# A change to a kernel

A Trainium2 kernel in raw Bass. Each change is traced through the code before it is run; then its result is given, and at the end why.

## The inputs

From the reference program:

~~~python
D_MODEL = 1024
BATCH = 1
SEQ = 256
DEPTH = 2
DEC_BATCH = 8
DEC_SEQ = 4
PAST_LEN = 256
PAGE_SIZE = 128
N_HEADS = 8
HEAD_DIM = D_MODEL // N_HEADS
IDX_HEADS = 8
IDX_DIM = 64
IDX_TOPK = 256
IDX_QBLOCK = 64
ATTN_SCALE = HEAD_DIM ** -0.5
ATTN_SPLITS = (N_HEADS * HEAD_DIM,
               2 * N_HEADS * HEAD_DIM,
               3 * N_HEADS * HEAD_DIM,
               3 * N_HEADS * HEAD_DIM + IDX_HEADS * IDX_DIM,
               3 * N_HEADS * HEAD_DIM + IDX_HEADS * IDX_DIM + IDX_DIM)
ATTN_IN = 3 * N_HEADS * HEAD_DIM + IDX_HEADS * IDX_DIM + IDX_DIM + IDX_HEADS
GM_CHUNK = 128
GM_WIDTH = D_MODEL
GM_GROUPS = 8
GM_GROUP_DIM = GM_WIDTH // GM_GROUPS
D_FF = 2816
N_EXPERTS = 8
TOP_K_EXPERTS = 2
D_FF_EXPERT = 3584
N_ATTN_LAYERS = (DEPTH + 1) // 2
N_GMLP_LAYERS = DEPTH // 2
EPS = 1e-6
NEG = -1e30
kernel_name = 'dsa_gmlp_hybrid_step'
~~~

The reference program's inputs, by name, type and shape:

~~~text
x_prompt: float32 [1, 256, 1024]
x_sample: float32 [8, 4, 1024]
cache_k: float32 [1, 20, 128, 8, 128]
cache_v: float32 [1, 20, 128, 8, 128]
cache_kidx: float32 [1, 20, 128, 64]
page_table: int32 [8, 2]
norm_mix: float32 [2, 1024]
norm_ffn: float32 [2, 1024]
attn_w_in: float32 [1, 1024, 3656]
attn_g_q: float32 [1, 128]
attn_g_k: float32 [1, 128]
attn_g_kidx: float32 [1, 64]
attn_w_out: float32 [1, 1024, 1024]
gm_w_in: float32 [1, 1024, 2048]
gm_ln_g: float32 [1, 1024]
gm_ln_b: float32 [1, 1024]
gm_w_s: float32 [1, 8, 128, 128]
gm_b_s: float32 [1, 8, 128]
gm_w_out: float32 [1, 1024, 1024]
ffn_w_gate: float32 [1, 1024, 2816]
ffn_w_up: float32 [1, 1024, 2816]
ffn_w_down: float32 [1, 2816, 1024]
moe_w_router: float32 [1, 1024, 8]
moe_w_gate: float32 [1, 8, 1024, 3584]
moe_w_up: float32 [1, 8, 1024, 3584]
moe_w_down: float32 [1, 8, 3584, 1024]
~~~

## The kernel

This version passes the check below. Parts that the changes do not touch are left out, as marked.

~~~python
import itertools
from contextlib import ExitStack
import concourse.bass as bass
from concourse import mybir
from concourse.alu_op_type import AluOpType as ALU
F32 = mybir.dt.float32
F32R = mybir.dt.float32r
I32 = mybir.dt.int32
ACT = mybir.ActivationFunctionType
AX = mybir.AxisListType
P = 128
D = 1024
# ... lines 13 to 15 left out
NS = NSEQ * TS
T = NP + NS
ROWS = [P, P, NS]
H, HD = 8, 128
# ... lines 20 to 26 left out
E = 8
CH = 512
NCH = DFE // CH
SLOT = KD * CH
RING = 7
# ... lines 32 to 36 left out
MAXBLK = (T + P - 1) // P
ITEMS = E * MAXBLK
# ... lines 39 to 43 left out
GATE, UP, DOWN = range(3)
# ... lines 45 to 54 left out
U0 = 2 * RING
class Bank:
    def __init__(self, banks, full, freed):
        self.banks, self.full_sem, self.freed_sem = banks, full, freed
# ... lines 59 to 62 left out
    def ap(self, name):
        return self.banks[self.index[name] % len(self.banks)]
    def full(self, name):
        return self.full_sem, self.index[name] + 1
    def freed(self, name):
        n = self.index[name]
        who = self.order[n]
        return self.freed_sem[who], self.order[:n + 1].count(who)
# ... lines 71 to 77 left out
def build(nc, a, out):
    ctx = ExitStack()
    def sem(name):
        return ctx.enter_context(nc.semaphore(name))
    def sb(name, shape, dt=F32, stack=None):
        return (stack or ctx).enter_context(nc.sbuf_tensor(name, shape, dt))
    def both(name, shape, stack=None):
        with ExitStack() as under:
            bits12 = sb(name + "_r", shape, F32R, stack=under)
        return sb(name, shape, stack=stack), bits12
# ... lines 88 to 101 left out
    iota = sb("iota", [P, P])
# ... lines 103 to 192 left out
    moe = ExitStack()
    wqh = sb("wqh", [P, NH, HALF], F32R, stack=moe)
    assert NH * HALF >= 2 * KD * T + 1024
    htok = sb("htok", [P, 5, D], F32R, stack=moe)
    sel = sb("sel", [P, 3, E], stack=moe)
    slot_of = sb("slot_of", [P, 3, ITEMS + 1], stack=moe)
    comb = sb("comb", [P, 3, ITEMS + 1], stack=moe)
    cnt_i = sb("cnt_i", [1, 1], I32, stack=moe)
    pick = sb("pick", [P, 3, P], F32R, stack=moe)
# ... lines 202 to 208 stand in the diff
    lg = sb("lg", [P, 3, 2 * E], stack=route)
    wk = sb("wk", [P, 3, 2 * E], stack=route)
    r8 = sb("r8", [P, 3, 8], stack=route)
    l8 = sb("l8", [P, 3, 8], stack=route)
    ex = sb("ex", [P, 3, E], stack=route)
    cden = sb("cden", [P, 3, 4], stack=route)
    pos = sb("pos", [P, 3, E], stack=route)
    cnt = sb("cnt", [P, 8], stack=route)
    route.close()
    heTl = sb("heTl", [P, CH], F32R, stack=moe)
    he = sb("he", [P, CH], stack=moe)
    xtok = sb("xtok", [P, 3, D], stack=moe)
    router_only = ExitStack()
    uT = sb("uT", [P, KD, T], stack=router_only)
    squares = sb("squares", [P, 3, CH], stack=router_only)
    wr = sb("wr", [P, KD, E], stack=router_only)
    wrg = sb("wrg", [P, KD, E], stack=router_only)
# ... lines 226 to 234 stand in the diff
    A = Bank(banks[0:6], a_full, {"act": a_act, "dve": a_dve})
    B = Bank(banks[6:8], b_full, {"act": b_act, "dve": b_dve})
    w_in = [sem(f"w_in{i}") for i in range(RING)]
    x_in = [sem(f"x_in{i}") for i in range(3)]
    par_in, pt_in, kip_in, gm_in, wr_in, ws_in = (sem(n) for n in
        ("par_in", "pt_in", "kip_in", "gm_in", "wr_in", "ws_in"))
    const, zeros, chain, achain, pchain = (sem(n) for n in ("const", "zeros", "chain", "achain", "pchain"))
    sq_act, sq_dve, root, h_ready = (sem(n) for n in ("sq_act", "sq_dve", "root", "h_ready"))
    par_ok, kisq_ok, kiroot, kiT_ok, kip2_ok, kieps_ok = (sem(n) for n in ("par_ok", "kisq_ok", "kiroot", "kiT_ok", "kip2_ok", "kieps_ok"))
    hg_ready = sem("hg_ready")
    score_ok, masked, smask_ok, selw_ok = (sem(n) for n in ("score_ok", "masked", "smask_ok", "selw_ok"))
    qsq, qroot, qk_ok = (sem(n) for n in ("qsq", "qroot", "qk_ok"))
    neg_ok, exp_ok, p_ok = (sem(n) for n in ("neg_ok", "exp_ok", "p_ok"))
    kt_free, part_used = sem("kt_free"), sem("part_used")
    v_head, v_tail, v_used, o_used = (sem(n) for n in ("v_head", "v_tail", "v_used", "o_used"))
    pair_ok, stat_zero, stat_head = (sem(n) for n in ("pair_ok", "stat_zero", "stat_head"))
    stored, kv_stored = sem("stored"), sem("kv_stored")
    ln_ok, lnroot, ws_ok, wsS_ok = (sem(n) for n in ("ln_ok", "lnroot", "ws_ok", "wsS_ok"))
    mk_ok, mix_ok, ln_bad = (sem(n) for n in ("mk_ok", "mix_ok", "ln_bad"))
    moe_zero, neg_m1, ex_ok, sel_ok, items_ok = (sem(n) for n in ("moe_zero", "neg_m1", "ex_ok", "sel_ok", "items_ok"))
    d_head, d_tail, p_tail, d_used = (sem(n) for n in ("d_head", "d_tail", "p_tail", "d_used"))
    h_head, h_tail, hh_head, hh_tail = (sem(n) for n in ("h_head", "h_tail", "hh_head", "hh_tail"))
    q_head, q_tail, q_used = sem("q_head"), sem("q_tail"), sem("q_used")
    usq_ok, usum_ok, r_ok, rk_ok, silu_ok, prod_ok, gelu_ok = (sem(n) for n in
        ("usq_ok", "usum_ok", "r_ok", "rk_ok", "silu_ok", "prod_ok", "gelu_ok"))
    late_ok = sem("late_ok")
    ss_zero, ss_ok, ssum_ok, rroot, uT_ok, wrg_ok = (sem(n) for n in
# ... lines 262 to 267 stand in the diff
    SCORES = {3 + g: g for g in range(6)}
    NU = 6
    unit_tile = [0, 0, 1, 1, 1, 1]
# ... lines 271 to 296 left out
    for half in range(2):
# ... lines 298 to 300 left out
        for half in range(2):
# ... lines 302 to 337 left out
    for half in range(2):
# ... lines 339 to 358 left out
        for half in range(2):
# ... lines 360 to 381 left out
        last = min(4 * i + 3, NFB - 1)
        stream += [(("fg", i), A.full(("fg", last))), (("fu", i), A.full(("fu", last)))]
    for half in range(2):
        for part in range(3):
# ... lines 386 to 400 left out
    for half in range(2):
# ... lines 402 to 405 left out
    for half in range(2):
        for part in range(3):
            quarters += [(("fd", half, part), "rows", q) for q in range(min(8, NFB - 8 * part) // 2)]
    for half in range(2):
# ... lines 410 to 432 left out
    def of_pair(g, pg, e, part, bank=None):
# ... lines 434 to 447 left out
    def token_rows(m, low):
        if m < 2:
            return htok[:, 2 * low + m, :]
        return htok[NS * low:NS * low + NS, 4, :]
    def half_of(g, h, ring=ring):
        return ring[expert_slot(g)][:, HALF * h:HALF * h + HALF]
    def place(kind, c, h=1):
# ... lines 455 to 467 stand in the diff
    assert PER_ITEM % RING == 0 and HI % NH == 0
    x_prompt, x_sample = a["x_prompt"][0], a["x_sample"].rearrange("b t d -> (b t) d")
# ... lines 470 to 485 left out
    def _(sp):
        sp.dma_start(pt_i[0:1, :], a["page_table"].rearrange("(o b) n -> o (b n)", o=1)).then_inc(pt_in, 16)
        for m in range(1, 3):
            src = x_prompt[P * m:P * m + P, :] if m < 2 else x_sample
            sp.dma_start(xin[0:ROWS[m], m, :], src).then_inc(x_in[m], 16)
        for n, (name, _) in enumerate(stream):
# ... lines 492 to 505 left out
            if name == ("vp", 3):
                for group, pair, rows in (("v", o_v, tok), ("kt", o_k, ktok)):
                    for half in range(2):
                        sp.wait_ge(*A.freed((group, 2, half)))
                    for m in range(3):
                        sp.dma_start(rows_of(pair, m), rows[0:ROWS[m], m, :]).then_inc(kv_stored, 16)
# ... lines 512 to 522 left out
            elif name[0] in ("kp", "vp"):
                for j in range(2 * PAGES):
                    pg = sp.value_load(pt_i[0:1, 4 * name[1] + j:4 * name[1] + j + 1], min_val=0, max_val=n_pool - 1)
                    src = cache[name[0]][bass.ds(pg, 1), :, :].rearrange("o s c -> (o s) c")
                    sp.dma_start(ring[s][:, D * j:D * j + D], src).then_inc(got, 16)
# ... lines 528 to 555 left out
        for g, (kind, c) in enumerate(PRO + BODY):
            if g < RING:
                sp.wait_ge(*stream[N0 + g - RING][1])
            else:
                sp.wait_ge(q_tail, U0 + 2 * (g - RING + 1))
            expert_tile(c // NCH, g, kind, c % NCH)
        sp.wait_ge(items_ok, 1)
        last_item = sp.value_load(cnt_i[0:1, 0:1], min_val=E - 1, max_val=ITEMS - 1)
        def expert_body(i, tiles):
            for t, (kind, c) in enumerate(tiles):
                g = len(PRO) + t
                sp.wait_ge(q_tail, i * HI + (U0 + 2 * (g - RING + 1)))
# ... lines 568 to 572 left out
    def _(pool):
        done = [0]
        def link(ins):
            done[0] += 1
            ins.then_inc(pchain, 1)
            pool.wait_ge(pchain, done[0])
# ... lines 579 to 582 left out
        def select(t, op, fill, base, pattern, cm):
            return nc.gpsimd.affine_select(out=t, in_=t, compare_op=op, fill=fill, base=base, pattern=pattern,
                                           channel_multiplier=cm)
# ... lines 586 to 604 left out
        nc.gpsimd.iota(iota[:], [[1, P]], base=0, channel_multiplier=0,
                       allow_small_or_imprecise_dtypes=True).then_inc(const, 1)
        memsets((pair_sel[:], 0.0))
        for part in range(2):
# ... lines 609 to 631 left out
        nc.gpsimd.memset(big_r[:, 2 * CH:6 * CH].bitcast(F32), 0.0).then_inc(stat_zero, 1)
        pool.wait_ge(*A.freed(("wst", 1)))
        select(wsT[:], ALU.is_ge, 0.0, 0, [[0, 8], [1, P]], -1).then_inc(ws_ok, 1)
# ... lines 635 to 640 stand in the diff
        last = nc.gpsimd.memset(htok[2 * NS:P, 4, :].bitcast(F32), 0.0)
        last.then_inc(moe_zero, 1)
        pool.wait_ge(items_ok, 1)
        for m in range(3):
            r = ROWS[m]
            for blk in range(1, MAXBLK):
# ... lines 647 to 655 stand in the diff
        done = [0]
        def link(ins):
            done[0] += 1
            ins.then_inc(achain, 1)
            act.wait_ge(achain, done[0])
        def copy(dst, src):
            return nc.scalar.activation(dst, src, ACT.Copy)
        def store(dst, src):
            nonlocal N_STORED
            N_STORED += 1
            act.dma_start(dst, src).then_inc(stored, 16)
        split = [0]
        def heads_before(stop):
            while split[0] < stop:
# ... lines 670 to 674 left out
                copy(its_heads(n), in_tile(n)).then_inc(d_head, 1)
                split[0] += 1
        def h_heads(ready, seen, src=hL):
# ... lines 678 to 684 stand in the diff
        act.dma_start(small[32:33, :], a["attn_g_q"]).then_inc(par_in, 16)
        act.dma_start(small[33:34, :], a["attn_g_k"]).then_inc(par_in, 16)
        act.dma_start(small[34:35, 0:ID], a["attn_g_kidx"]).then_inc(par_in, 16)
        act.dma_start(small[34:35, ID:P], a["attn_g_kidx"]).then_inc(par_in, 16)
        def raw_heads(n, name, chunks, dst):
            for m in chunks:
                act.wait_ge(*A.freed((name, m)))
                nc.scalar.activation(dst[:, m, :], xT[:, m, :], ACT.Copy, scale=gT[:, 8 * n + m:8 * n + m + 1])\
# ... lines 693 to 721 left out
        nc.scalar.activation(rt[:], B.ap("kissq")[:, 0:T], ACT.Sqrt, scale=1.0 / P).then_inc(b_act, 1)
        heads_before(3)
        for q in range(4):
            act.wait_ge(*A.full(("kipt", q)))
            copy(kipT[:, 4 * q:4 * q + 4, :], A.ap(("kipt", q))[:].rearrange("p (a s) -> p a s", a=4)).then_inc(a_act, 1)
        def take_indexer(n):
            if n == 0:
# ... lines 729 to 731 left out
                copy(kitok[0:NS, 2, :], kio[0:NS, 2, 0:ID]).then_inc(a_act, 1)
# ... lines 733 to 736 left out
            elif n in SCORES:
# ... lines 738 to 740 left out
                nc.scalar.activation(rl[:, g, :], A.ap(("is", g))[:], ACT.Relu, scale=ID ** -0.5).then_inc(a_act, 1)
        for n in range(17):
# ... lines 743 to 748 left out
            if n >= 1:
# ... lines 750 to 753 left out
                nc.scalar.activation(rt2[:, j % 2, :], B.ap(("qkn", j))[:, 0:T], ACT.Sqrt, bias=epst[:, 0:1],
                                     scale=1.0 / HD).then_inc(b_act, 1)
# ... lines 756 to 762 left out
        for m in range(3):
            act.wait_ge(*A.full(("v", m, 0)))
            copy(tok[0:ROWS[m], m, 0:CH], A.ap(("v", m, 0))[0:ROWS[m], :]).then_inc(a_act, 1)
        for m in range(3):
            act.wait_ge(*A.full(("kt", m, 0)))
            copy(ktok[0:ROWS[m], m, 0:CH], A.ap(("kt", m, 0))[0:ROWS[m], :]).then_inc(a_act, 1)
# ... lines 769 to 775 left out
        def take_kt(n):
# ... lines 777 to 779 left out
            copy(KT[:, n % 2, 0:4, :], A.ap(("ktr", n, 0))[:].rearrange("p (h s) -> p h s", h=4)).then_inc(a_act, 1)
        def value_head(n):
# ... lines 782 to 784 left out
            copy(value_heads(n), value_page(n)).then_inc(v_head, 1)
        def take_pair(i):
# ... lines 787 to 789 left out
            copy(so_sb[:, i % 2, 0:CH], A.ap(("ov", i, 0))[:]).then_inc(a_act, 1)
        take_kt(0)
        value_head(0)
        for b in range(NSEQ):
# ... lines 794 to 796 left out
            if 1 <= b <= NU:
# ... lines 798 to 801 left out
                copy(PT[:, u % 2, :], A.ap(("pt", u))[:]).then_inc(a_act, 1)
# ... lines 803 to 814 left out
        copy(stS, B.ap("st")[:]).then_inc(b_act, 1)
        act.wait_ge(*B.full("stn"))
        copy(stN, B.ap("stn")[0:NS, 0:H * NS]).then_inc(b_act, 1)
# ... lines 818 to 837 left out
        def hidden_head(f):
            act.wait_ge(prod_ok, f + 1)
            copy(hh[:, f, :], hhl[:, f, :]).then_inc(hh_head, 1)
# ... lines 841 to 865 left out
        act.dma_start(lng[:], a["gm_ln_g"][0:1, :].broadcast_to([P, D])).then_inc(gm_in, 16)
        act.dma_start(lnb[:], a["gm_ln_b"][0:1, :].broadcast_to([P, D])).then_inc(gm_in, 16)
# ... lines 868 to 873 left out
        nc.scalar.activation(rk[0:NS, 2:3], sums[0:NS, T + 2 * E:T + 2 * E + 1], ACT.Sqrt, bias=epst[0:NS, 0:1],
                             scale=1.0 / D)
        nc.scalar.activation(rt[:], sums[:, 0:T], ACT.Sqrt, bias=epst[:, 0:1], scale=1.0 / D).then_inc(b_act, 1)
        for half in range(2):
            heads_before(GV0 + QU * half + QU + WD)
            for m in range(3):
# ... lines 880 to 882 left out
                nc.scalar.activation(gv[0:r, m, CH * half:CH * half + CH], A.ap(("gv", m, half))[0:r, :], ACT.Gelu,
                                     scale=rk[0:r, m:m + 1]).then_inc(a_act, 1)
        for q in range(2):
            act.wait_ge(*A.full(("wst", q)))
            copy(wsT[:, 4 * q:4 * q + 4, :], A.ap(("wst", q))[:].rearrange("p (g i) -> p g i", g=4)).then_inc(a_act, 1)
# ... lines 888 to 902 left out
        def take_xtok(m, half):
            r = ROWS[m]
            copy(xtok[0:r, m, CH * half:CH * half + CH], A.ap(("xo", m, half))[0:r, :]).then_inc(a_act, 1)
        nc.scalar.activation(rtok[0:1, 3:4], epst[0:1, 0:1], ACT.Sqrt)
        act.wait_ge(ss_zero, 1)
        for m in range(KD):
            heads_before(min(GO0 + m + 1 + WD, GO0 + KD))
            act.wait_ge(*A.freed(("go", m)))
            nc.scalar.activation(uT[:, m, :], xT[:, m, :], ACT.Copy, scale=gT[:, 24 + m:25 + m]).then_inc(uT_ok, 1)
            if m == 5:
                for t in range(3):
                    act.wait_ge(*A.full(("xo", t, 0)))
                    half_squares(t, 0)
                    take_xtok(t, 0)
        for t in range(3):
            act.wait_ge(*A.full(("xo", t, 1)))
            half_squares(t, 1)
        act.wait_ge(ssum_ok, 1)
        nc.scalar.activation(rtok[:, 0:3], ss[:, 0, 0:3], ACT.Sqrt, bias=epst[:, 0:1], scale=1.0 / D).then_inc(rroot, 1)
# ... lines 922 to 925 left out
        for m in range(3):
            for half in range(2):
                act.wait_ge(*A.full(("ho", m, half)))
                r = ROWS[m]
                nc.scalar.activation(token_rows(m, 0)[:, CH * half:CH * half + CH], A.ap(("ho", m, half))[0:r, :], ACT.Copy,
                                     scale=rtok[0:r, m:m + 1]).then_inc(hoh_ok, 1)
        GA_BANK = [banks[7], banks[1]]
        def take_rows(n, bank, half):
            act.wait_ge(ro_full, n)
            copy(xgr[:, CH * half:CH * half + CH], bank[:]).then_inc(xgr_ok, 1)
        def take_gathered(bank, half):
            return copy(xgh[:, 4 * half:4 * half + 4, :], bank[:].rearrange("p (k s) -> p k s", k=4)).then_inc(xgh_ok, 1)
        def head(i, n):
            if n % 2 == 0:
                act.wait_ge(*arrival(i, n // 2))
            if n >= NH:
                act.wait_ge(q_used, i * HI + (U0 + n - NH + 1))
            copy(hi_buf(n), half_of(n // 2, n % 2)).then_inc(q_head, 1)
        def silu(i, c):
            nc.scalar.activation(he[:], banks[c % NCH % 2][:], ACT.Silu).then_inc(sg_ok, 1)
        def take_heT(i, c):
            act.wait_ge(t_full, i * NCH + (c + 1))
            copy(heTh[:], banks[6][:]).then_inc(heTh_ok, 1)
# ... lines 949 to 952 left out
        for half in range(2):
            take_rows(half + 1, banks[6 + half], half)
        for half in range(2):
            act.wait_ge(ga_full, half + 1)
            take_gathered(banks[6 + half], half)
        for m in range(3):
            act.wait_ge(neg_m1, m + 1)
            nc.scalar.activation(ex[0:ROWS[m], m, :], lg[0:ROWS[m], m, 0:E], ACT.Exp,
                                 bias=cden[0:ROWS[m], m, 0:1]).then_inc(ex_ok, 1)
        for n in range(NH, HPRO + 3):
            head(0, n)
            if n == HPRO:
                act.wait_ge(q_used, U0 + 2)
                silu(0, 0)
        act.wait_ge(items_ok, 1)
        last_item = act.value_load(cnt_i[0:1, 0:1], min_val=E - 1, max_val=ITEMS - 1)
        def act_body(i, tiles):
            halves = 2 * len(tiles)
            last = tiles is LAST
            for p in range(3, halves if last else halves + 3):
                head(i, HPRO + p)
                kind, c = BODY[p // 2 % PER_ITEM]
                if p < halves and tiles[p // 2][0] == DOWN and (p % 2 == 0 or tiles[p // 2] == LAST[-1] and last):
                    c = tiles[p // 2][1]
                    if c < NCH - 1 or not last or p % 2:
                        take_heT(i, c)
# ... lines 979 to 1005 stand in the diff
    def _(dve):
        v = nc.vector
        done = [0]
        def link(ins):
            done[0] += 1
            ins.then_inc(chain, 1)
            dve.wait_ge(chain, done[0])
        split, turned = [F0], [KD]
        def tails_before(stop):
            while split[0] < stop:
                n = split[0]
                dve.wait_ge(d_head, n + 1)
                v.tensor_tensor(in_tile(n, ring_r), in_tile(n), its_heads(n).bitcast(F32), ALU.subtract)\
                 .then_inc(d_tail, 1)
                split[0] += 1
        def h_tail_of(c):
            turned[0] += 1
            dve.wait_ge(h_head, turned[0])
            v.tensor_tensor(hL_r[:, c, :], hL[:, c, :], hT_r[:, c, :].bitcast(F32), ALU.subtract).then_inc(h_tail, 1)
        def raw_tail(n, m, heads):
            turned[0] += 1
            dve.wait_ge(h_head, turned[0])
            v.scalar_tensor_tensor(out=hL_r[:, m, :], in0=xT[:, m, :], scalar=gT[:, 8 * n + m:8 * n + m + 1],
                                   in1=heads[:, m, :].bitcast(F32), op0=ALU.mult, op1=ALU.subtract).then_inc(h_tail, 1)
            k = KD * (n - 1) + m
            dve.wait_ge(usq_ok, k + 1)
            if m == 0:
                v.tensor_copy(rt[:], usq[:, 0, :]).then_inc(usum_ok, 1)
# ... lines 1034 to 1040 stand in the diff
            dve.wait_ge(*A.full(("xt", c)))
            if c == 0:
                dve.wait_ge(*A.freed("par"))
            v.tensor_scalar(hE[:, c, :], A.ap(("xt", c))[:, 0:T], gT[:, c:c + 1], None, ALU.mult).then_inc(hg_ready, 1)
# ... lines 1045 to 1048 left out
        link(v.tensor_scalar(madd_t[:], vmask[:], 1.0, -NEG, ALU.subtract, ALU.mult))
# ... lines 1050 to 1068 left out
        for c in range(KD):
            v.tensor_tensor(hN[:, c, :], hE[:, c, :], rt[:], ALU.mult).then_inc(h_ready, 1)
# ... lines 1071 to 1073 left out
        v.scalar_tensor_tensor(out=kiT[:], in0=A.ap("ki")[:, 0:T], scalar=gT[:, 34:35], in1=rt[:],
                               op0=ALU.mult, op1=ALU.mult).then_inc(a_dve, 1)
        dve.wait_ge(*A.full("wi"))
        v.tensor_scalar(wi[:], A.ap("wi")[:, 0:2 * IH].rearrange("p (m h) -> p m h", m=2), IH ** -0.5, None, ALU.mult)
        v.tensor_scalar(wiT[:], A.ap("wi")[0:IH, 64:64 + NS], IH ** -0.5, None, ALU.mult).then_inc(a_dve, 1)
        dve.wait_ge(*A.freed("wi"))
        for c in range(KD):
            dve.wait_ge(h_head, c + 1)
            v.tensor_tensor(hE_r[:, c, :], hN[:, c, :], hT_r[:, c, :].bitcast(F32), ALU.subtract).then_inc(h_tail, 1)
        dve.wait_ge(*A.full("wrep"))
        v.tensor_tensor(selw[:, 0, :], selm[:, 0, :], A.ap("wrep")[:, 0:NS], ALU.mult)
        v.tensor_tensor(selw[:, 1, :], selm[:, 1, :], A.ap("wrep")[:, 0:NS], ALU.mult).then_inc(a_dve, 1)
# ... lines 1086 to 1112 left out
        def rounds():
# ... lines 1114 to 1126 left out
            v.tensor_scalar(sc0[:], sc0[:], MARKED, NEG, ALU.is_gt, ALU.mult).then_inc(smask_ok, 1)
            v.tensor_scalar(sc1[:], sc1[:], MARKED, NEG, ALU.is_gt, ALU.mult).then_inc(smask_ok, 1)
# ... lines 1129 to 1138 left out
        for n in range(16):
            dve.wait_ge(*B.freed(("qkn", n)))
            link(v.reciprocal(rt2[:, n % 2, :], rt2[:, n % 2, :]))
            dst, g = (qT, 32) if n < 8 else (kT, 33)
            v.scalar_tensor_tensor(out=dst[:, n % 8, :], in0=A.ap(("qk", n))[:, 0:T], scalar=gT[:, g:g + 1],
                                   in1=rt2[:, n % 2, :], op0=ALU.mult, op1=ALU.mult).then_inc(a_dve, 1)
# ... lines 1145 to 1150 left out
        for name, dst in (("v", tok), ("kt", ktok)):
            for m in range(3):
                r = ROWS[m]
                dve.wait_ge(*A.full((name, m, 1)))
                v.tensor_copy(dst[0:r, m, CH:D], A.ap((name, m, 1))[0:r, :]).then_inc(a_dve, 1)
# ... lines 1156 to 1167 left out
        def softmax_out(u, rows, nh, w, half):
            dve.wait_ge(exp_ok, u + 1)
            link(v.reciprocal(st[0:rows, 2 * (u % 2) + 1, 4:4 + nh], st[0:rows, 2 * (u % 2) + 1, 0:nh]))
            v.tensor_tensor(half, half, st[0:rows, 2 * (u % 2) + 1, 4:4 + nh].unsqueeze(2).broadcast_to([rows, nh, w]),
                            ALU.mult).then_inc(p_ok, 1)
# ... lines 1173 to 1260 left out
        for half in range(2):
# ... lines 1262 to 1275 left out
        v.tensor_tensor(wrg[:], wr[:], gT[:, 24:32].unsqueeze(2).broadcast_to([P, KD, E]), ALU.mult).then_inc(wrg_ok, 1)
# ... lines 1277 to 1300 left out
        for c in range(KD):
            dve.wait_ge(*A.full(("gu", c)))
            v.tensor_tensor(gu[:, c, :], A.ap(("gu", c))[:, 0:T], rt[:], ALU.mult).then_inc(a_dve, 1)
# ... lines 1304 to 1318 left out
        for g in range(8):
# ... lines 1320 to 1329 left out
            v.tensor_tensor(hL[:, g, :], hL[:, g, :], gu[:, g, :], ALU.mult).then_inc(mix_ok, 1)
# ... lines 1331 to 1337 left out
        v.tensor_copy(lgT[:], B.ap("rtT")[0:E, 0:T]).then_inc(b_dve, 1)
# ... lines 1339 to 1350 left out
        for m in range(3):
            r = ROWS[m]
            link(v.max(r8[0:r, m, :], lg[0:r, m, 0:E]))
            v.tensor_scalar(cden[0:r, m, 0:1], r8[0:r, m, 0:1], -1.0, None, ALU.mult).then_inc(neg_m1, 1)
# ... lines 1355 to 1361 left out
        for m in range(3):
            for half in range(2):
                r, part = ROWS[m], slice(CH * half, CH * half + CH)
                dve.wait_ge(hoh_ok, 2 * m + half + 1)
                v.scalar_tensor_tensor(out=token_rows(m, 1)[:, part], in0=A.ap(("ho", m, half))[0:r, :],
                                       scalar=rtok[0:r, m:m + 1], in1=token_rows(m, 0)[:, part].bitcast(F32),
                                       op0=ALU.mult, op1=ALU.subtract).then_inc(a_dve, 1)
# ... lines 1369 to 1382 left out
        v.tensor_copy(pos[0:NS, 2, :], A.ap("pos")[0:NS, 2 * E:3 * E]).then_inc(a_dve, 1)
        dve.wait_ge(*A.freed("pos"))
        for m in range(3):
# ... lines 1386 to 1388 left out
            link(v.tensor_scalar(slot_of[0:r, m, 0:E], pos[0:r, m, :], -FAR, None, ALU.add))
        link(v.tensor_copy(slot_of[NS:2 * NS, 2, 0:E], slot_of[0:NS, 2, 0:E]))
        def picks(item):
            for m in range(3):
                r = P
                last = v.tensor_scalar(pick[0:r, m, :], iota[0:r, :], slot_of[0:r, m, bass.ds(item, 1)], None,
                                       ALU.is_equal)
            return last
        picks(0).then_inc(pick_ok, 1)
        link(v.tensor_reduce(r8[0:1, 0, 0:1], cnt[0:1, 0:E], AX.X, ALU.max))
        link(v.tensor_scalar(r8[0:1, 0, 1:2], r8[0:1, 0, 0:1], float(P), float(E), ALU.is_gt, ALU.mult))
        link(v.tensor_scalar(r8[0:1, 0, 2:3], r8[0:1, 0, 0:1], float(2 * P), float(E), ALU.is_gt, ALU.mult))
        link(v.tensor_tensor(r8[0:1, 0, 3:4], r8[0:1, 0, 1:2], r8[0:1, 0, 2:3], ALU.add))
# ... lines 1402 to 1410 stand in the diff
        def tail(i, n):
            dve.wait_ge(q_head, i * HI + (n + 1))
            minus(lo_buf(n), half_of(n // 2, n % 2), hi_buf(n)).then_inc(q_tail, 1)
        def gathered_tails(bank, half, n):
            dve.wait_ge(xgh_ok, n)
            part = slice(4 * half, 4 * half + 4)
            minus(xgl[:, part, :], bank[:].rearrange("p (k s) -> p k s", k=4), xgh[:, part, :]).then_inc(xg_ok, 1)
        def hidden(i, c):
            dve.wait_ge(sg_ok, i * NCH + (c + 1))
            v.tensor_tensor(he[:], he[:], banks[2 + c % NCH % 2][:], ALU.mult).then_inc(he_ok, 1)
        def heT_tails(i, c):
            dve.wait_ge(heTh_ok, i * NCH + (c + 1))
            minus(heTl[:], banks[6][:], heTh[:]).then_inc(heT_ok, 1)
        tail(0, 0)
        for half in range(2):
# ... lines 1426 to 1431 left out
        dve.wait_ge(q_used, U0 + HPRO)
        hidden(0, 0)
        def dve_body(i, tiles):
            halves = 2 * len(tiles)
            last = tiles is LAST
            for p in range(3, halves if last else halves + 3):
                tail(i, HPRO + p)
                if p < halves and tiles[p // 2][0] == DOWN:
                    c = tiles[p // 2][1]
                    if p % 2 == (1 if last and c == NCH - 1 else 0):
                        heT_tails(i, c)
# ... lines 1443 to 1464 stand in the diff
    def _(pe):
        mm = nc.tensor.matmul
        tr = nc.tensor.transpose
        def weights(name):
            pe.wait_ge(*arrived_at[name])
        def sum_of_squares(n):
# ... lines 1471 to 1473 left out
            last = mm(bank[:, 0:T], ones[:], rt[:], start=True, stop=True)
# ... lines 1475 to 1515 left out
        def project_tokens_split(name, half, n0, tails, seen=None):
# ... lines 1517 to 1546 left out
        for p in range(4):
            project(("qi", p), w3("qi"), P * p, (hg_ready, 1) if p == 0 else None, hE)
            if p == 1:
                B.room(pe, ("ssq", 0))
                pe.wait_ge(sq_dve, 1)
                mm(B.ap(("ssq", 0))[:, 0:T], ones[:], hT[:, 0, :], start=True, stop=True).then_inc(b_full, 1)
# ... lines 1553 to 1568 left out
        mm(B.ap("kissq")[:, 0:T], ones[:], kisq[:], start=False, stop=True).then_inc(b_full, 1)
# ... lines 1570 to 1579 left out
        mm(A.ap("wrep")[:, 0:NS], rep8[:], wiT[:], start=True, stop=True).then_inc(a_full, 1)
# ... lines 1581 to 1629 left out
        for half in range(2):
# ... lines 1631 to 1760 left out
        for half in range(2):
# ... lines 1762 to 1781 left out
        for half in range(2):
# ... lines 1783 to 1791 left out
        for c in range(KD):
            project_split(("gu", c), GU0 + c, hL_r)
            if c == 1:
                A.room(pe, "wsr")
                pe.wait_ge(ws_ok, 1)
                mm(A.ap("wsr")[0:NS, 0:8 * TS], rep4[:], wsT[0:TS, :, 0:TS], start=True, stop=True).then_inc(a_full, 1)
# ... lines 1798 to 1848 left out
        for m in range(4):
            r = ROWS[m] if m < 3 else P
            parts = list(range(min(m, 2) + 1)) if m < 3 else [0, 1, 2]
            for k in parts:
                kr = ROWS[k]
                left = upper[0:kr, 0:r] if k == m else ones[0:kr, 0:r]
                last = mm(A.ap("pos")[0:r, E * m:E * m + E], left, sel[0:kr, k, :], start=(k == 0), stop=(k == parts[-1]))
        last.then_inc(a_full, 1)
        def gather_rows(half, bank):
            part = slice(CH * half, CH * half + CH)
            for m in range(2):
                for low in range(2):
# ... lines 1861 to 1868 stand in the diff
            last.then_inc(ga_full, 1)
        def scatter(k, bank):
            m, half = k // 2, k % 2
# ... lines 1872 to 1877 stand in the diff
            w_h, w_l = hi_buf(n), lo_buf(n)
            if kind != DOWN:
                bank = banks[2 * kind + c % NCH % 2][:]
                for j in range(4):
                    k, part = 4 * h + j, slice(CH * j, CH * j + CH)
                    mm(bank, xgh[:, k, :], w_h[:, part], start=(k == 0), stop=False)
                    mm(bank, xgh[:, k, :], w_l[:, part], start=False, stop=False)
                    last = mm(bank, xgl[:, k, :], w_h[:, part], start=False, stop=(k == KD - 1))
            else:
                for j in range(2):
                    left = slice(P * (2 * h + j), P * (2 * h + j) + P)
# ... lines 1889 to 1895 left out
            last.then_inc(q_used, 1)
        def turn(i, c):
            pe.wait_ge(he_ok, i * NCH + (c + 1))
            for j in range(4):
                last = tr(banks[6][:, P * j:P * j + P], he[:, P * j:P * j + P], ident[:])
# ... lines 1901 to 1903 left out
        spare(A.ap("spare"), pickT[:, 0:P], ysbh[:, 0:CH], 14)
        pe.wait_ge(*A.freed(("ho", 2, 1)))
        pe.wait_ge(pick_ok, 1)
        pe.wait_ge(*B.freed("rt"))
# ... lines 1908 to 1914 stand in the diff
        for n in range(HPRO):
            half_tile(0, n, *PRO[n // 2])
        pe.wait_ge(items_ok, 1)
        last_item = pe.value_load(cnt_i[0:1, 0:1], min_val=E - 1, max_val=ITEMS - 1)
        def pe_body(i, tiles):
            last = tiles is LAST
            for p in range(2 * len(tiles)):
                kind, c = tiles[p // 2]
                if p % 2 == 0:
                    if kind == GATE:
# ... lines 1925 to 1928 left out
                            pe.wait_ge(sg_ok, i * NCH + max(c - 1, 1))
                    elif kind == UP or c == NCH - 1 and last:
                        turn(i, c - 1 if kind == UP else c)
# ... lines 1932 to 1969 stand in the diff
END_BANK = [0, 1, 2, 3, 6, 7]
INS = ["x_prompt", "x_sample", "cache_k", "cache_v", "cache_kidx", "page_table", "norm_mix", "norm_ffn",
       "attn_w_in", "attn_g_q", "attn_g_k", "attn_g_kidx", "attn_w_out", "gm_w_in", "gm_ln_g", "gm_ln_b",
       "gm_w_s", "gm_b_s", "gm_w_out", "ffn_w_gate", "ffn_w_up", "ffn_w_down", "moe_w_router", "moe_w_gate",
       "moe_w_up", "moe_w_down"]
OUTS = {
    "y_prompt": (1, NP, D), "y_sample": (NSEQ, TS, D),
    "k_prompt": (1, NP // P, P, H, HD), "v_prompt": (1, NP // P, P, H, HD), "kidx_prompt": (1, NP // P, P, ID),
    "k_sample": (1, NSEQ, TS, H, HD), "v_sample": (1, NSEQ, TS, H, HD), "kidx_sample": (1, NSEQ, TS, ID),
    "gm_v_sample": (1, NSEQ, TS, D),
# ... lines 1980 to 1997 left out
~~~

## The check

Each version is built for the chip and then run in the instruction-level simulator with its race detector on. The run must end, and the outputs must be finite and agree with the reference within bounds. A version can fail by a data race, a semaphore race, a deadlock, NaN or inf, wrong values, a read of memory that it has not written, or a refusal by the build. The simulator fills memory that was never written with NaN and refuses most reads of bytes that still belong to an earlier tile.

## Change 1, to the kernel above

~~~diff
--- before.py
+++ after.py
@@ -202,7 +202,7 @@
     pickT = sb("pickT", [P, 3 * P], F32R, stack=moe)
     xgh = sb("xgh", [P, KD, P], F32R, stack=moe)
     xgl = sb("xgl", [P, KD, P], F32R, stack=moe)
-    ysbh = sb("ysbh", [P, D], F32R, stack=moe)
+    ysb, ysbh = both("ysbh", [P, D], moe)
     xgr, ysbl = both("ysbl", [P, D], moe)
     heTh = sb("heTh", [P, CH], F32R, stack=moe)
     route = ExitStack()
@@ -226,9 +226,18 @@
     lgT = sb("lgT", [E, T], stack=router_only)
     router_only.close()
     wql = sb("wql", [P, NH, HALF], F32R, stack=moe)
+    comb2 = sb("comb2", [P, ITEMS, 3, 2], F32R, stack=moe)
+    wcol = sb("wcol", [P, 3, 4], F32R, stack=moe)
+    ids = sb("ids", [P, 4], stack=moe)
+    dump = sb("dump", [P, 1], stack=moe)
+    w_slot = sb("w_slot", [P, 2], stack=moe)
+    idx_from = sb("idx_from", [P, 1], I32, stack=moe)
+    idx_to = sb("idx_to", [P, 1], I32, stack=moe)
     ss = sb("ss", [P, 2, 4], stack=moe)
     rtok = sb("rtok", [P, 4], stack=moe)
     moe.close()
+    x_rows = nc.dram_tensor("x_rows", [T + P, D], F32).ap()
+    z_rows = nc.dram_tensor("z_rows", [T + P, D], F32).ap()
     banks = [ctx.enter_context(nc.psum_tensor(f"bank{i}", [P, 512], F32)) for i in range(8)]
     a_full, a_act, a_dve = sem("a_full"), sem("a_act"), sem("a_dve")
     b_full, b_act, b_dve = sem("b_full"), sem("b_act"), sem("b_dve")
@@ -262,6 +271,10 @@
         ("ss_zero", "ss_ok", "ssum_ok", "rroot", "uT_ok", "wrg_ok"))
     t_full, pg_full, ga_full, sc_full = (sem(n) for n in ("t_full", "pg_full", "ga_full", "sc_full"))
     ro_full, xgr_ok = sem("ro_full"), sem("xgr_ok")
+    wcol_zero, wcol_ok, ix_full, to_ok, from_ok, w_ok, y_out = (sem(n) for n in
+        ("wcol_zero", "wcol_ok", "ix_full", "to_ok", "from_ok", "w_ok", "y_out"))
+    x_set, z_set, xg_in, z_in, xtok_in = (sem(n) for n in ("x_set", "z_set", "xg_in", "z_in", "xtok_in"))
+    gathers, scatters = sem("gathers"), sem("scatters")
     heTh_ok, xgh_ok, hoh_ok, yh_ok = (sem(n) for n in ("heTh_ok", "xgh_ok", "hoh_ok", "yh_ok"))
     sg_ok, he_ok, heT_ok, xg_ok, pickT_ok, y_ok, pick_ok, sc_ok = (sem(n) for n in
         ("sg_ok", "he_ok", "heT_ok", "xg_ok", "pickT_ok", "y_ok", "pick_ok", "sc_ok"))
@@ -455,13 +468,12 @@
         return 2 * BODY.index((kind, c)) + h
     def after_half(i, p):
         return q_used, i * HI + (U0 + HPRO + p + 1)
-    SCAT = {place(DOWN, 0) + 2 * k: k for k in range(6)}
+    SLOTS_OF = place(DOWN, 0)
+    NEXT_OF = place(DOWN, 1)
     TURN_PICK = place(DOWN, 2)
-    ROWS_OF = {place(GATE, 5): 0, place(UP, 5): 1}
-    TAKE_ROWS = {place(DOWN, 4): 0, place(GATE, 6): 1}
     TURN_ROWS = {place(DOWN, 4): 0, place(GATE, 6): 1}
     TAKE = {place(DOWN, 5): 0, place(GATE, NCH, 0): 1}
-    BASE = {q_used: U0, q_tail: U0, pickT_ok: 1, y_ok: 1, sc_ok: 6}
+    BASE = {q_used: U0, q_tail: U0, y_out: 2}
     def start_counters(engine, *sems):
         for s in sems:
             engine.sem_inc(s, BASE[s])
@@ -635,6 +647,9 @@
         nc.gpsimd.memset(ss[:], 0.0).then_inc(ss_zero, 1)
         pool.wait_ge(stored, 16 * 4)
         pool.wait_ge(*A.freed(("go", KD - 1)))
+        nc.gpsimd.iota(ids[:, 0:3], [[P, 3]], base=P, channel_multiplier=1, allow_small_or_imprecise_dtypes=True)
+        nc.gpsimd.iota(dump[:], [[1, 1]], base=0, channel_multiplier=1, allow_small_or_imprecise_dtypes=True)
+        nc.gpsimd.memset(wcol[:].bitcast(F32), 0.0)
         for t, v in ((slot_of, -FAR), (comb, 0.0), (lg, MARK), (l8, MARK), (pickT, 0.0), (ysbh, 0.0)):
             last = nc.gpsimd.memset(t[:] if t.dtype == F32 else t[:].bitcast(F32), v)
         link(last)
@@ -647,9 +662,41 @@
                 last = nc.gpsimd.tensor_scalar(slot_of[0:r, m, E * blk:E * blk + E], pos[0:r, m, :], -FAR - P * blk, None, ALU.add)
         link(last)
         nc.gpsimd.tensor_copy(slot_of[NS:2 * NS, 2, E:ITEMS], slot_of[0:NS, 2, E:ITEMS]).then_inc(late_ok, 1)
-        pool.wait_ge(late_ok, 1)
-        pool.wait_ge(ga_full, 2)
-        nc.gpsimd.memset(ysbl[:].bitcast(F32), 0.0).then_inc(y_ok, 1)
+        pool.wait_ge(hoh_ok, 6)
+        for m in range(3):
+            pool.dma_start(x_rows[P * m + P:P * m + P + ROWS[m], :], token_rows(m, 0).bitcast(F32)).then_inc(x_set, 16)
+        pool.dma_start(x_rows[0:P, :], token_rows(0, 0).bitcast(F32)).then_inc(xg_in, 16)
+        pool.wait_ge(*A.freed(("ho", 2, 1)))
+        pool.wait_ge(x_set, 16 * 3)
+        for m in range(3):
+            pool.dma_start(x_rows[P * m + P:P * m + P + ROWS[m], :], token_rows(m, 1).bitcast(F32), accum_op=ALU.add)\
+                .then_inc(x_set, 16)
+        pool.wait_ge(*A.freed(("xo", 2, 1)))
+        for m in range(3):
+            pool.dma_start(z_rows[P * m + P:P * m + P + ROWS[m], :], xtok[0:ROWS[m], m, :]).then_inc(z_set, 16)
+        pool.dma_start(z_rows[0:P, :], xtok[:, 0, :]).then_inc(z_in, 16)
+        pool.wait_ge(x_set, 16 * 6)
+        pool.wait_ge(xg_in, 16)
+        pool.wait_ge(z_set, 16 * 3)
+        pool.wait_ge(z_in, 16)
+        pool.wait_ge(items_ok, 1)
+        last_item = pool.value_load(cnt_i[0:1, 0:1], min_val=E - 1, max_val=ITEMS - 1)
+        with pool.Fori(0, last_item) as i:
+            pool.wait_ge(from_ok, i + 1)
+            pool.wait_ge(ga_full, i * 2 + 2)
+            pool.sem_inc(gathers, 1)
+            pool.indirect_dma_start(out=xgr[:], out_offset=None, in_=x_rows,
+                                    in_offset=bass.IndirectOffsetOnAxis(ap=idx_from[:, 0:1], axis=0)).then_inc(xg_in, 16)
+            pool.wait_ge(to_ok, i + 1)
+            pool.wait_ge(y_out, i * 2 + 4)
+            pool.wait_ge(z_in, i * 16 + 16)
+            pool.sem_inc(scatters, 1)
+            pool.indirect_dma_start(out=z_rows, out_offset=bass.IndirectOffsetOnAxis(ap=idx_to[:, 0:1], axis=0),
+                                    in_=ysb[:], in_offset=None, compute_op=ALU.add).then_inc(z_in, 16)
+        pool.wait_ge(z_in, last_item * 16 + 16)
+        pool.sem_inc(scatters, 1)
+        for m in range(3):
+            pool.dma_start(xtok[0:ROWS[m], m, :], z_rows[P * m + P:P * m + P + ROWS[m], :]).then_inc(xtok_in, 16)
     @block.scalar
     def _(act):
         nonlocal N_STORED
@@ -678,7 +725,7 @@
             for c in range(KD):
                 act.wait_ge(ready, seen + c + 1)
                 copy(hT_r[:, c, :], src[:, c, :]).then_inc(h_head, 1)
-        start_counters(act, pickT_ok)
+        start_counters(act, y_out)
         act.dma_start(xin[:, 0, :], x_prompt[0:P, :]).then_inc(x_in[0], 16)
         for r, w in enumerate((a["norm_mix"][0], a["norm_ffn"][0], a["norm_mix"][1], a["norm_ffn"][1])):
             act.dma_start(small[8 * r:8 * r + 8, :], w.rearrange("(c p) -> c p", p=P)).then_inc(par_in, 16)
@@ -979,27 +1026,30 @@
                     if c < NCH - 1 or not last:
                         act.wait_ge(*after_half(i, place(GATE, c + 1)))
                         silu(i, c + 1)
-                if p == TURN_PICK + 2:
-                    act.wait_ge(pg_full, i + 1)
-                    act.wait_ge(sc_full, i * 6 + 6)
+                if p == TURN_PICK + 2 and last:
+                    act.wait_ge(pg_full, 1)
                     copy(pickT[:, 0:T], banks[7][:, 0:T]).then_inc(pickT_ok, 1)
-                if p in TAKE_ROWS and not last:
-                    half = TAKE_ROWS[p]
-                    take_rows(i * 2 + (half + 3), GA_BANK[half], half)
                 if p in TAKE and not last:
                     half = TAKE[p]
                     act.wait_ge(*after_half(i, place(UP, NCH - 1, half)))
                     act.wait_ge(ga_full, i * 2 + (half + 3))
                     take_gathered(GA_BANK[half], half)
             act.wait_ge(*after_half(i, halves - 1))
-            act.wait_ge(sc_full, i * 6 + 6)
+            act.wait_ge(z_in, i * 16 + 16)
+            if not last:
+                act.wait_ge(w_ok, i + 1)
             for half in range(2):
-                copy(ysbh[:, CH * half:CH * half + CH], banks[4 + half][:]).then_inc(yh_ok, 1)
+                part = slice(CH * half, CH * half + CH)
+                if last:
+                    copy(ysbh[:, part], banks[4 + half][:]).then_inc(yh_ok, 1)
+                else:
+                    nc.scalar.activation(ysb[:, part], banks[4 + half][:], ACT.Copy, scale=w_slot[:, 0:1])\
+                        .then_inc(y_out, 1)
         with act.Fori(0, last_item) as i:
             act_body(i, BODY)
         act_body(last_item, LAST)
         for m in range(3):
-            act.wait_ge(sc_ok, last_item * 6 + (2 * m + 14))
+            act.wait_ge(sc_ok, 2 * m + 2)
             store(rows_of(o_y, m), xtok[0:ROWS[m], m, :])
         act.wait_ge(stored, 16 * N_STORED)
     @block.vector
@@ -1034,7 +1084,7 @@
             else:
                 dve.wait_ge(usum_ok, k)
                 v.tensor_tensor(rt[:], rt[:], usq[:, m % 2, :], ALU.add).then_inc(usum_ok, 1)
-        start_counters(dve, sc_ok, y_ok, q_tail)
+        start_counters(dve, q_tail)
         dve.wait_ge(*A.full("par"))
         v.tensor_copy(gT[:], A.ap("par")[:, 0:35]).then_inc(a_dve, 1)
         for c in range(KD):
@@ -1402,9 +1452,13 @@
         v.tensor_scalar(cnt_i[0:1, 0:1], r8[0:1, 0, 3:4], float(E - 1), None, ALU.add).then_inc(items_ok, 1)
         dve.wait_ge(items_ok, 1)
         last_item = dve.value_load(cnt_i[0:1, 0:1], min_val=E - 1, max_val=ITEMS - 1)
+        def weights_of(item):
+            return v.tensor_copy(wcol[:, :, 1:3], comb2[:, bass.ds(item, 1), :, :].rearrange("p i m c -> p (i m) c"))
+        def row_numbers(dst, c):
+            return v.tensor_tensor(dst[:, 0:1], banks[7][:, c:c + 1], dump[:, 0:1], ALU.max)
         def add_back(i, k, bank):
             m, half = k // 2, k % 2
-            dve.wait_ge(sc_full, i * 6 + (k + 1))
+            dve.wait_ge(sc_full, k + 1)
             x = xtok[0:ROWS[m], m, CH * half:CH * half + CH]
             v.scalar_tensor_tensor(out=x, in0=bank[0:ROWS[m], :], scalar=comb[0:ROWS[m], m, bass.ds(i, 1)],
                                    in1=x, op0=ALU.mult, op1=ALU.add).then_inc(sc_ok, 1)
@@ -1443,22 +1497,37 @@
                 if p % 6 == 0 and p >= 6:
                     dve.wait_ge(*after_half(i, place(UP, p // 6)))
                     hidden(i, p // 6)
-                if p - 2 in SCAT:
-                    add_back(i, SCAT[p - 2], banks[7])
-                if p == TURN_PICK + 3 and not last:
-                    dve.wait_ge(pg_full, i + 1)
+                if p == SLOTS_OF + 2 and not last:
+                    dve.wait_ge(ix_full, i * 2 + 1)
+                    dve.wait_ge(z_in, i * 16 + 16)
+                    row_numbers(idx_to, 0).then_inc(to_ok, 1)
+                    dve.wait_ge(y_out, i * 2 + 2)
+                    v.tensor_scalar(w_slot[:, 0:1], banks[7][:, 1:2], banks[7][:, 2:3], None, ALU.add)\
+                        .then_inc(w_ok, 1)
                     picks(i + 1).then_inc(pick_ok, 1)
+                if p == NEXT_OF + 2 and not last:
+                    dve.wait_ge(ix_full, i * 2 + 2)
+                    dve.wait_ge(xg_in, i * 16 + 16)
+                    row_numbers(idx_from, 4).then_inc(from_ok, 1)
+                    weights_of(i + 1).then_inc(wcol_ok, 1)
                 if p in TAKE and not last:
                     gathered_tails(GA_BANK[TAKE[p]], TAKE[p], i * 2 + (TAKE[p] + 3))
-            for half in range(2):
+            for half in range(2 if last else 0):
                 part = slice(CH * half, CH * half + CH)
-                dve.wait_ge(yh_ok, i * 2 + (half + 1))
+                dve.wait_ge(yh_ok, half + 1)
                 minus(ysbl[:, part], banks[4 + half][:], ysbh[:, part]).then_inc(y_ok, 1)
         GA_BANK = [banks[7], banks[1]]
+        v.tensor_copy(wcol[:, 0:2, 0:1].rearrange("p m c -> p (m c)"), ids[:, 0:2])
+        v.tensor_copy(wcol[0:NS, 2, 0:1], ids[0:NS, 2:3])
+        weights = comb[:, :, 1:ITEMS + 1].rearrange("p m i -> p i m")
+        link(v.tensor_copy(comb2[:, :, :, 0], weights))
+        link(v.tensor_tensor(comb2[:, :, :, 1], weights, comb2[:, :, :, 0].bitcast(F32), ALU.subtract))
+        weights_of(0).then_inc(wcol_ok, 1)
         dve.wait_ge(late_ok, 1)
         with dve.Fori(0, last_item) as i:
             dve_body(i, BODY)
         dve_body(last_item, LAST)
+        dve.wait_ge(xtok_in, 16 * 3)
         for k in range(6):
             add_back(last_item + 1, k, banks[END_BANK[k]])
     @block.tensor
@@ -1861,8 +1930,7 @@
                     mm(bank[:], pick[:, m, :], token_rows(m, low)[:, part], start=(m == 0 and low == 0), stop=False)
             last = mm(bank[:], pick[:, 2, :], htok[:, 4, part], start=False, stop=True)
             last.then_inc(ro_full, 1)
-        def turn_rows(n, half, bank):
-            pe.wait_ge(xgr_ok, n)
+        def turn_rows(half, bank):
             for j in range(4):
                 c = 4 * half + j
                 last = tr(bank[:, P * j:P * j + P], xgr[:, P * c:P * c + P], ident[:])
@@ -1872,6 +1940,10 @@
             part, left = slice(CH * half, CH * half + CH), pickT[:, P * m:P * m + P]
             mm(bank[:], left, ysbh[:, part], start=True, stop=False)
             mm(bank[:], left, ysbl[:, part], start=False, stop=True).then_inc(sc_full, 1)
+        def numbers(c):
+            for m in range(3):
+                last = mm(banks[7][:, c:c + 4], pick[:, m, :], wcol[:, m, :], start=(m == 0), stop=(m == 2))
+            last.then_inc(ix_full, 1)
         def half_tile(i, n, kind, c):
             h = n % 2
             pe.wait_ge(q_tail, i * HI + (U0 + n + 1))
@@ -1908,7 +1980,8 @@
         for half in range(2):
             gather_rows(half, banks[6 + half])
         for half in range(2):
-            turn_rows(half + 1, half, banks[6 + half])
+            pe.wait_ge(xgr_ok, half + 1)
+            turn_rows(half, banks[6 + half])
         spare(A.ap("spare"), pickT[:, 0:P], ysbh[:, 0:CH], 5)
         pe.wait_ge(*A.freed("pos"))
         pe.wait_ge(xg_ok, 2)
@@ -1932,38 +2005,34 @@
                     if kind == DOWN:
                         pe.wait_ge(heT_ok, i * NCH + (c + 1))
                         if c == 0:
-                            pe.wait_ge(y_ok, i * 2 + 2)
+                            pe.wait_ge(y_out, i * 2 + 2)
                 elif kind == GATE and c == NCH:
                     pe.wait_ge(xg_ok, i * 2 + 4)
                 half_tile(i, HPRO + p, kind, c)
-                if p in SCAT:
-                    k = SCAT[p]
-                    if k == 0:
-                        pe.wait_ge(pickT_ok, i + 1)
-                    pe.wait_ge(sc_ok, i * 6 + (k + 6))
-                    scatter(k, banks[7])
-                if p == TURN_PICK:
-                    pe.wait_ge(sc_ok, i * 6 + 12)
+                if p == SLOTS_OF and not last:
+                    pe.wait_ge(wcol_ok, i + 1)
+                    pe.wait_ge(pick_ok, i + 1)
+                    numbers(0)
+                if p == NEXT_OF and not last:
+                    pe.wait_ge(pick_ok, i + 2)
+                    numbers(4)
+                if p == TURN_PICK and last:
                     for m in range(3):
                         r = ROWS[m]
                         piece = tr(banks[7][:, P * m:P * m + r], pick[0:r, m, :].bitcast(F32), ident[0:r, 0:r])
                     piece.then_inc(pg_full, 1)
-                if p in ROWS_OF and not last:
-                    half = ROWS_OF[p]
+                if p in TURN_ROWS and not last:
+                    half = TURN_ROWS[p]
                     if half == 0:
-                        pe.wait_ge(pick_ok, i + 2)
-                        pe.wait_ge(pickT_ok, i + 2)
+                        pe.wait_ge(xg_in, i * 16 + 32)
                     else:
                         pe.wait_ge(sg_ok, i * NCH + 6)
-                    gather_rows(half, (banks[7], banks[1])[half])
-                if p in TURN_ROWS and not last:
-                    half = TURN_ROWS[p]
-                    turn_rows(i * 2 + (half + 3), half, (banks[7], banks[1])[half])
+                    turn_rows(half, (banks[7], banks[1])[half])
         with pe.Fori(0, last_item) as i:
             pe_body(i, BODY)
         pe_body(last_item, LAST)
-        pe.wait_ge(y_ok, last_item * 2 + 4)
-        pe.wait_ge(pickT_ok, last_item + 2)
+        pe.wait_ge(y_ok, 2)
+        pe.wait_ge(pickT_ok, 1)
         for k in range(6):
             scatter(k, banks[END_BANK[k]])
     return ctx
~~~

### Trace

1. The hunks, in order.
- `ysbh` becomes the pair `ysb, ysbh` over the same bytes.
- New SBUF after `wql`: `comb2`, `wcol`, `ids`, `dump`, `w_slot`, `idx_from`, `idx_to`. New DRAM: `x_rows`, `z_rows`.
- New semaphores. Unlike the rest, `gathers` and `scatters` are only incremented.
- Place tables: `SLOTS_OF`, `NEXT_OF`; `BASE` gets `y_out: 2`.
- Pool: two iotas and a memset, DRAM staging, and a loop of one gather and one accumulating scatter per item, then a reload of `xtok`.
- ACT: row and pick copies leave the body; `ysb` is written with scale `w_slot`.
- DVE: `row_numbers`, `weights_of`, `comb2`; `add_back` only at the end.
- PE: `numbers` into bank 7; scatter matmuls only at the end; `turn_rows` waits on `xg_in`.

2. Shapes. NS = 32, T = 288, MAXBLK = 3, ITEMS = 24. `x_rows` has 416 rows; block m=2 fills 384 to 415, exactly the end. `ids` holds 128 + p + 128m, at most 415 on the rows copied. Twelve-bit F32R values hold that exactly. An empty slot gives 0, and `ALU.max` with `dump` turns it into p, below 128. Real rows are 128 or more, so the indices are unique in a DMA, as the Trainium skill's DMA page requires for an accumulating scatter. Rows 0 to 127 of both DRAM tensors are also filled, so no gather reads NaN.

3. Does the duplicated block m=2 double a number? `slot_of[NS:2*NS, 2]` copies rows 0 to 31, so `pick` is one there too. `wcol` is set to 0 and only `wcol[0:NS, 2, 0:1]` gets ids, so column 0 is not doubled. `comb` starts at 0.0 and the printed lines put nothing in its rows 32 to 63 of m=2; writers in omitted lines are unseen. `add_back(last_item + 1)` reads item i at comb column i+1, and `comb[:, :, 1:ITEMS + 1]` uses the same offset. That closes the values.

4. Staging. `pool.wait_ge(hoh_ok, 6)` precedes the store of the high parts; `A.freed(("ho", 2, 1))` precedes the low parts. `x_set` must reach 48 before the `accum_op=ALU.add` DMAs, so they do not overlap earlier writes of the same bytes. Accumulation is issued from Pool, which the DMA page demands. All three DMAs of a group are counted to the full total: 48, then 96. For `xtok`, `A.freed(("xo", 2, 1))` is the last half-1 copy, and `hoh_ok` covers ACT's earlier half-0 copies, as ACT is FIFO. The engine of the half-1 copy is in omitted lines.

5. Gather counts. `xg_in` is 16 before the loop. Trip i=0: DVE waits 16, writes `idx_from`, `from_ok`=1; Pool needs `ga_full` 2, which the two prelude turns give; the gather lifts `xg_in` to 32; PE waits `i * 16 + 32` = 32. Trip 3: DVE waits 64, PE waits 80. Final trip, i = last_item-1: PE waits last_item*16+16. One gather is in flight at a time, so partial increments cannot satisfy another's wait. The old `xgr` readers are covered by `ga_full`.

6. Scatter counts. `z_in` starts at 16. Trip 0: `idx_to` after 16; `y_out` starts at 2 and reaches 4 when both halves of `ysb` exist; Pool waits `i * 2 + 4` = 4; `z_in` becomes 32. Trip 1: ACT waits 32 before overwriting `ysb`, DVE waits 32 before `idx_to`. In LAST ACT waits last_item*16+16, the value after the final scatter. Closed.

7. `w_slot`: DVE waits `y_out` i*2+2, so ACT's reads of trip i-1 are done; ACT waits `w_ok` i+1. PE's first DOWN waits `y_out` i*2+2: 2 on trip 0, met by `start_counters`; 4 on trip 1, after banks 4 and 5 are read. Banks 4 and 5 on trip 0 were released through the `("ho", 2, 1)` and `"pos"` waits.

8. Bank 7, one trip. `numbers(0)` follows `xg_ok` (2 in the prelude, i*2+4 at GATE NCH), so old readers are gone. DVE reads columns 0 to 2 after `ix_full` 2i+1, then `picks(i + 1)` raises `pick_ok` to i+2. PE waits on that before `numbers(4)`, so DVE's reads precede the second write. The second start flag clears bits, not data. DVE reads column 4 after 2i+2; the turn into bank 7 waits on `xg_in`, which depends on `from_ok`. No collision. In LAST the transposes use bank 7 after the last tails, and the end scatters wait `pickT_ok` 1.

9. Bank 1: the turn at GATE 6 waits `sg_ok` i*NCH+6, the silu of c=5, the last reader of bank 1. Closed.

10. `pick` and `wcol`: `picks(i + 1)` comes after `numbers(0)` has read the old pick; `weights_of(i + 1)` after `numbers(4)`; the next `numbers(0)` waits `wcol_ok` i+2. Closed.

11. Cycle? DVE at p = NEXT_OF+2 waits for PE's work after half NEXT_OF, whose tail DVE issued two steps earlier. Pool's gather needs only that and old turns, and PE needs it first at DOWN 4, well after DOWN 1. Scatter i needs the end of ACT's body i, which needs scatter i-1 only. No cycle.

12. End: `sc_full` counts 1 to 6, `sc_ok` 2, 4, 6, both from 0 now. `xtok_in` 48 precedes `add_back`. `ysbl` is fully written in LAST before the scatter, so its removed memset is not missed; `xgr` on the same bytes was last read in the final loop trip.

13. Operands. `row_numbers` has one PSUM input and one SBUF input. The `w_slot` op has a PSUM tensor and a PSUM pointer scalar, and pointer scalars do not count against the PSUM page's limit. The int32 output holds small integers. The rearrange `(i m)` merges, as i has size 1.

14. Space. Growth is 576 + 48 + 16 + 4 + 8 + 4 + 4 = 660 bytes before padding. Listed moe buffers plus a ring of 7 slots of 16,384 bytes, with `NH` taken as 3, come near 223,000 bytes, already above the 208 KiB that the SBUF page leaves after descriptor scratch. So the scratch setting or an unseen overlay matters, and Pool now issues its first visible DMAs. `NH`, the constants and that setting are left out, so the total cannot be formed. `ss` also moves up. This is the residual doubt.

15. Weighing: no printed line yields a race, hang or wrong value. The riskiest new access is the scatter out of `ysb`, closed by `act.wait_ge(z_in, i * 16 + 16)`. The most likely failure is a build refusal over space or Pool DMA scratch, then an overlay clash. The forecast is a pass.

Verdict before the run: it passes the check (chance of passing: 66 in 100).

### Result

The version passed the check. It also gave the right result on a Trainium2 chip.

## Why change 1 passed

A near version failed with a data race:

~~~text
RaceCondition: Single-core race (core 0)
READ(miss) without proper synchronization with prior op WRITE(miss) which is DVE instruction #719, but this READ is only synchronized with DVE instructions through #715.
Prior Instruction I-4315 : DVE TensorScalarPtr wait:S[z_in]>=R[DVE_tmp_4312] out=[dt.float32@miss_set:[[2, 128], [1, 1]]] in=[dt.float32@bank7_set:[[512, 128], [1, 1]], 0, dt.float32@dump_set:[[1, 128], [1, 1]]] op0=AluOpType.is_equal reverse0=False op1=AluOpType.mult reverse1=False apply_transpose=False is_tensor_scalar_addr=False is_scalar_tensor_tensor=True is_tensor_tensor_scan=False negate_second_output=False  update:S[chain]++1
[cut]
~~~

From that version to this one (the hunks that bear on the fault; 2 others are left out):

~~~diff
--- before.py
+++ after.py
@@ -227,8 +227,8 @@
     router_only.close()
     wql = sb("wql", [P, NH, HALF], F32R, stack=moe)
+    comb2 = sb("comb2", [P, ITEMS, 3, 2], F32R, stack=moe)
     wcol = sb("wcol", [P, 3, 4], F32R, stack=moe)
     ids = sb("ids", [P, 4], stack=moe)
     dump = sb("dump", [P, 1], stack=moe)
-    miss = sb("miss", [P, 2], stack=moe)
     w_slot = sb("w_slot", [P, 2], stack=moe)
     idx_from = sb("idx_from", [P, 1], I32, stack=moe)
@@ -648,6 +648,6 @@
         pool.wait_ge(stored, 16 * 4)
         pool.wait_ge(*A.freed(("go", KD - 1)))
-        nc.gpsimd.iota(ids[:, 0:3], [[P, 3]], base=1, channel_multiplier=1, allow_small_or_imprecise_dtypes=True)
-        nc.gpsimd.iota(dump[:], [[1, 1]], base=T + 1, channel_multiplier=1, allow_small_or_imprecise_dtypes=True)
+        nc.gpsimd.iota(ids[:, 0:3], [[P, 3]], base=P, channel_multiplier=1, allow_small_or_imprecise_dtypes=True)
+        nc.gpsimd.iota(dump[:], [[1, 1]], base=0, channel_multiplier=1, allow_small_or_imprecise_dtypes=True)
         nc.gpsimd.memset(wcol[:].bitcast(F32), 0.0)
         for t, v in ((slot_of, -FAR), (comb, 0.0), (lg, MARK), (l8, MARK), (pickT, 0.0), (ysbh, 0.0)):
@@ -1454,13 +1454,7 @@
         last_item = dve.value_load(cnt_i[0:1, 0:1], min_val=E - 1, max_val=ITEMS - 1)
         def weights_of(item):
-            w = comb[:, :, bass.ds(item + 1, 1)]
-            link(v.tensor_copy(wcol[:, :, 1:2], w))
-            v.tensor_tensor(wcol[:, :, 2:3], w, wcol[:, :, 1:2].bitcast(F32), ALU.subtract).then_inc(wcol_ok, 1)
+            return v.tensor_copy(wcol[:, :, 1:3], comb2[:, bass.ds(item, 1), :, :].rearrange("p i m c -> p (i m) c"))
         def row_numbers(dst, c):
-            link(v.scalar_tensor_tensor(out=miss[:, 0:1], in0=banks[7][:, c:c + 1], scalar=0.0, in1=dump[:, 0:1],
-                                        op0=ALU.is_equal, op1=ALU.mult))
-            link(v.scalar_tensor_tensor(out=miss[:, 1:2], in0=banks[7][:, c:c + 1], scalar=-1.0, in1=miss[:, 0:1],
-                                        op0=ALU.add, op1=ALU.add))
-            return v.tensor_copy(dst[:, 0:1], miss[:, 1:2])
+            return v.tensor_tensor(dst[:, 0:1], banks[7][:, c:c + 1], dump[:, 0:1], ALU.max)
         def add_back(i, k, bank):
             m, half = k // 2, k % 2
@@ -1516,5 +1510,5 @@
                     dve.wait_ge(xg_in, i * 16 + 16)
                     row_numbers(idx_from, 4).then_inc(from_ok, 1)
-                    weights_of(i + 1)
+                    weights_of(i + 1).then_inc(wcol_ok, 1)
                 if p in TAKE and not last:
                     gathered_tails(GA_BANK[TAKE[p]], TAKE[p], i * 2 + (TAKE[p] + 3))
@@ -1526,5 +1520,8 @@
         v.tensor_copy(wcol[:, 0:2, 0:1].rearrange("p m c -> p (m c)"), ids[:, 0:2])
         v.tensor_copy(wcol[0:NS, 2, 0:1], ids[0:NS, 2:3])
-        weights_of(0)
+        weights = comb[:, :, 1:ITEMS + 1].rearrange("p m i -> p i m")
+        link(v.tensor_copy(comb2[:, :, :, 0], weights))
+        link(v.tensor_tensor(comb2[:, :, :, 1], weights, comb2[:, :, :, 0].bitcast(F32), ALU.subtract))
+        weights_of(0).then_inc(wcol_ok, 1)
         dve.wait_ge(late_ok, 1)
         with dve.Fori(0, last_item) as i:
~~~

The easiest place to break is a DVE read of its own fresh result inside `dve.Fori`. `link` waits for `done[0]`, a Python count fixed when the body is traced. On a later trip, `chain` has already passed it, so the wait holds nothing.

The near version had such links in `row_numbers`. In the message the prior write is the `is_equal`/`mult` instruction into `miss`, with `update:S[chain]++1` and a wait on `z_in` against a register, hence the `idx_to` call in the loop. The read of `miss` was ordered only through #715, not #719. The reader is likely the next `scalar_tensor_tensor`, on a later trip; neither is printed.

Here `row_numbers` is one instruction, `v.tensor_tensor(dst[:, 0:1], banks[7][:, c:c + 1], dump[:, 0:1], ALU.max)`, with no intermediate. It works because real ids start at 128 and `dump` holds 0 to 127. The weight split is computed once into `comb2`, with its two `link` calls before the loop, where the count is true; in the loop `weights_of` is one copy.

The need for a wait between dependent DVE instructions is in the Trainium skill's VectorE page and in the message; the stale count comes from the code.

The trace in hindsight. The pass was reached without the deciding check: no step asks whether DVE reads its own result in the loop. Step 2 noted the `ALU.max` form and steps 5 to 10 closed the cross-engine counts, which recount correctly.

Step 1 is false in a detail: "Unlike the rest" overlooks `wcol_zero`, which is declared and then neither incremented nor waited on. That is harmless.

Step 11 is false twice. "needs only that and old turns": Pool's queue also puts gather i behind scatter i-1's waits. "which needs scatter i-1 only": ACT's end also waits for `w_ok` i+1 and the last half. Neither makes a cycle.

Step 14's total rested on a guessed `NH`; the build accepted the space, which settles that doubt. Steps 3, 4 and 7 leaned on left-out lines for `comb` writers, the `xo` copies and the bank mapping; the correct result leaves no fault there in the runs made.

To carry over. When a change adds dependent same-engine instructions to a hardware loop and orders them by waits on a semaphore that only rises, like `chain`, check that each wait value between them advances with the loop index; on such a semaphore a count fixed at trace time orders only the first trip.
